# A change to a kernel

A Trainium2 kernel in Tile. Each change is traced through the code before it is run; then its result is given, and at the end why.

## The inputs

From the reference program:

~~~python
D_MODEL = 1024
BATCH = 1
SEQ = 2048
DEPTH = 1
N_MIXERS = 2
N_MEM = 256
MEM_HEADS = 4
MEM_HD = 64
SB_HEADS = 12
SB_HD = 64
SB_BLOCK = 128
HG_HEADS = 6
HG_DK = 128
HG_DV = 128
HG_CHUNK = 64
D_FF = 4 * D_MODEL
D_MIX = SB_HEADS * SB_HD + MEM_HEADS * MEM_HD
SB_PROJ = 3 * SB_HEADS * SB_HD + MEM_HEADS * MEM_HD
HG_PROJ = 2 * HG_HEADS * HG_DK + 2 * HG_HEADS * HG_DV + MEM_HEADS * MEM_HD
N_LAYERS_A = (DEPTH + N_MIXERS - 1) // N_MIXERS
N_LAYERS_B = (DEPTH + N_MIXERS - 2) // N_MIXERS
DN_ALPHA = (2 * DEPTH) ** 0.25
DN_BETA = (8 * DEPTH) ** -0.25
LN_EPS = 1e-5
RMS_EPS = 1e-6
kernel_name = "hybrid_stickbreak_hgrn2_memxattn_deepnorm"
_drawn_inputs = setup_inputs
def setup_inputs(seed: int = 0) -> dict:
    key = jax.random.key(seed)
    ks = jax.random.split(key, 16)
    d_hg = HG_HEADS * HG_DK
    nrm = jax.random.normal
    return {
        "x": nrm(ks[0], (BATCH, SEQ, D_MODEL), jnp.float32),
        "mem": nrm(ks[1], (BATCH, N_MEM, D_MODEL), jnp.float32),
        "w_in_sb": nrm(ks[2], (N_LAYERS_A, D_MODEL, SB_PROJ), jnp.float32) * D_MODEL ** -0.5,
        "w_in_hg": nrm(ks[3], (N_LAYERS_B, D_MODEL, HG_PROJ), jnp.float32) * D_MODEL ** -0.5,
        "w_mem_kv": nrm(ks[4], (DEPTH, D_MODEL, 2 * MEM_HEADS * MEM_HD), jnp.float32) * D_MODEL ** -0.5,
        "lower_bounds": 1.0 + 0.1 * nrm(ks[5], (DEPTH, d_hg), jnp.float32),
        "hg_norm_g": 1.0 + 0.05 * nrm(ks[6], (N_LAYERS_B, HG_HEADS * HG_DV), jnp.float32),
        "w_out": nrm(ks[7], (DEPTH, D_MIX, D_MODEL), jnp.float32) * (D_MIX ** -0.5 * DN_BETA),
        "ln_mix_g": 1.0 + 0.05 * nrm(ks[8], (DEPTH, D_MODEL), jnp.float32),
        "ln_mix_b": 0.02 * nrm(ks[9], (DEPTH, D_MODEL), jnp.float32),
        "w_up": nrm(ks[10], (DEPTH, D_MODEL, D_FF), jnp.float32) * D_MODEL ** -0.5,
        "w_down": nrm(ks[11], (DEPTH, D_FF, D_MODEL), jnp.float32) * (D_FF ** -0.5 * DN_BETA),
        "ln_ffn_g": 1.0 + 0.05 * nrm(ks[12], (DEPTH, D_MODEL), jnp.float32),
        "ln_ffn_b": 0.02 * nrm(ks[13], (DEPTH, D_MODEL), jnp.float32),
    }
def setup_inputs(seed=0):
    import zlib
    import numpy as np
    out = dict(_drawn_inputs(seed))
    spreads = {}
    factors = {'ln_mix_b': 2.728, 'ln_ffn_b': 2.755}
    for name, (base, spread) in spreads.items():
        noise = np.random.default_rng([zlib.crc32(name.encode()), seed]).standard_normal(out[name].shape)
        drawn = base * np.exp(spread * noise) if base else spread * noise
        out[name] = __import__('jax').numpy.asarray(drawn.astype(out[name].dtype))
    for name, factor in factors.items():
        out[name] = (out[name] * factor).astype(out[name].dtype)
    return out
~~~

## The kernel

This version passes the check below.

~~~python
import math
from contextlib import ExitStack, nullcontext
import concourse.bass as bass
import concourse.tile as tile
from concourse import mybir
from concourse.masks import make_identity
from concourse._compat import with_exitstack
F32 = mybir.dt.float32
F16 = mybir.dt.float16
BF16 = mybir.dt.bfloat16
AF = mybir.ActivationFunctionType
ALU = mybir.AluOpType
AX = mybir.AxisListType
P = 128
C = 512
HD = 64
ALPHA = 2.0 ** 0.25
EPS = 1e-5
SX = 2.0 ** 5
SW = 2.0 ** 11
SP = 2.0 ** 14
SH = 2.0 ** 2
SD = 2.0 ** 12
ISQ = 1.0 / SW
SCORE = HD ** -0.5 / (SX * SX)
ISSUE = mybir.DependencyInfo(mybir.DependencyClass.NoSync, mybir.DependencyReason.DATA)
MASKED = -(2.0 ** 66)
@with_exitstack
def trunk_layer(ctx: ExitStack, tc: tile.TileContext, x, mem, w_in, w_kv, w_out,
                g1, b1, w_up, w_down, g2, b2, out):
    nc = tc.nc
    V, A, G, T = nc.vector, nc.scalar, nc.gpsimd, nc.tensor
    S, D = x.shape
    KT = D // P
    NM = mem.shape[0]
    NMB = NM // P
    MF = w_kv.shape[1] // 2
    SBW = (w_in.shape[1] - MF) // 3
    NP = SBW // P
    MP = MF // P
    NKO = w_out.shape[0] // P
    FF = w_up.shape[1]
    NF = FF // P
    NT = S // P
    NC = S // C
    TB = C // P
    NH = D // C
    HB = KT // 2
    sb = ctx.enter_context(tc.tile_pool(name="sb", bufs=1))
    banks = ExitStack()
    pools = {}
    def open_banks(**bufs):
        banks.close()
        pools["ps"] = banks.enter_context(tc.tile_pool(name="ps", bufs=1, space=bass.MemoryType.PSUM))
        pools["bufs"] = bufs
    ctx.callback(banks.close)
    open_banks(z=3, pt=2, av=1, pj=2)
    dr = ctx.enter_context(tc.tile_pool(name="dr", bufs=1, space=bass.MemoryType.DRAM))
    DMA_ROWS = [(h, i) for h in range(2) for i in (0, 1, 2, 3)]
    DMA_DIAG = [(h, 3) for h in range(2)]
    DMA_MEM = [0, 1, 2, 3]
    BY_FIRST = ((1, 4, 7), (2,))
    BY_LAST = ((), ())
    FIRSTN = 2
    BUFS = dict(X=16, g=14, st=3, ws=4, et=5, be=3, p2=6, tt=2, pw=4, g2=1)
    def sbt(tag, shape, dt, name):
        return sb.tile(shape, dt, tag=tag, name=name, bufs=BUFS[tag])
    def pst(tag, name):
        return pools["ps"].tile([P, C], F32, tag=tag, name=name, bufs=pools["bufs"][tag])
    free_banks = [("pj",)]
    bank_i = [0]
    def pst_any(name):
        bank_i[0] += 1
        return pst(free_banks[0][bank_i[0] % len(free_banks[0])], name)
    idf = sb.tile([P, P], F32, name="idf")
    make_identity(nc, idf)
    idb = sb.tile([P, P], BF16, name="idb")
    make_identity(nc, idb)
    mask = sb.tile([P, P], BF16, name="mask")
    G.memset(mask, MASKED)
    G.affine_select(out=mask, in_=mask, pattern=[[1, P]], compare_op=ALU.is_ge, fill=0.0,
                    base=0, channel_multiplier=-1)
    zero = sb.tile([P, 1], F32, name="zero")
    V.memset(zero, 0.0)
    NCT = 3
    cts = []
    for i in range(NCT):
        ct = sb.tile([P, C + 1], F32, name=f"ct{i}")
        V.memset(ct[:, C:C + 1], 1.0)
        cts.append(ct)
    ct_i = [0]
    hot = [0]
    def split_w(w, src, scale, on_pool):
        if on_pool:
            V.tensor_scalar(src, src, scale, None, ALU.mult)
            V.tensor_copy(w[:, 0, :], src)
            G.tensor_tensor(w[:, 1, :], src, w[:, 0, :], ALU.subtract)
        else:
            A.activation(w[:, 0, :], src, AF.Copy, scale=scale)
            V.scalar_tensor_tensor(w[:, 1, :], src, scale, w[:, 0, :], ALU.mult, ALU.subtract)
        return w
    def early():
        return tc.high_priority() if hot[0] else nullcontext()
    def load_cols(w, c0, name, on_pool=True):
        s = sbt("st", [P, KT, P], F32, name + "s")
        with early():
            nc.sync.dma_start(s, w[:, c0:c0 + P].rearrange("(k p) f -> p k f", p=P))
            wt = split_w(sbt("ws", [P, 2, D], F16, name), s.rearrange("p k f -> p (k f)"), SW, on_pool)
        return wt.rearrange("p j (k f) -> p j k f", f=P)
    def load_cols2(w, c0, name):
        hi = sbt("ws", [P, KT, 2 * P], F16, name + "h")
        lo = sbt("ws", [P, KT, 2 * P], F16, name + "l")
        for i in range(2):
            ks = slice(i * HB, (i + 1) * HB)
            s = sbt("st", [P, HB, 2 * P], F32, f"{name}s{i}")
            with early():
                nc.sync.dma_start(s, w[i * HB * P:(i + 1) * HB * P, c0:c0 + 2 * P].rearrange("(k p) f -> p k f", p=P))
                V.tensor_scalar(s, s, SW, None, ALU.mult)
                V.tensor_copy(hi[:, ks, :], s)
                G.tensor_tensor(lo[:, ks, :], s, hi[:, ks, :], ALU.subtract)
        return hi, lo
    trail = []
    pace = {}
    def mark(ins, cost):
        trail.append(((trail[-1][0] if trail else 0.0) + cost, ins))
    def set_pace(total, lead):
        pace.clear()
        if trail and total:
            pace.update(marks=list(trail), total=total, lead=lead, done=0.0, at=0)
    def paced(ins, cost):
        if not pace:
            return
        marks = pace["marks"]
        want = (pace["done"] / pace["total"] - pace["lead"]) * marks[-1][0]
        pace["done"] += cost
        if want <= 0:
            return
        while pace["at"] + 1 < len(marks) and marks[pace["at"] + 1][0] <= want:
            pace["at"] += 1
        tc.add_manual_dep(ins.ins, marks[pace["at"]][1].ins.name, ISSUE, reason="paced")
    def split_ps(hi, lo, src, scale):
        with early():
            A.activation(hi, src, AF.Copy, scale=scale)
            V.scalar_tensor_tensor(lo, src, scale, hi, ALU.mult, ALU.subtract)
    xT = {}
    def make_xT(store, src_tiles, c, nm):
        for h in range(2):
            for j in range(2):
                t = sbt("X", [P, HB, C], F16, f"{nm}{j}{c}_{h}")
                for k in range(HB):
                    store[c, j, h * HB + k] = t[:, k, :]
            for k in range(h * HB, (h + 1) * HB):
                pt = pst("pt", f"xt{c}_{k}")
                for i in range(TB):
                    T.transpose(pt[:, i * P:(i + 1) * P], src_tiles[i][:, k * P:(k + 1) * P], idf)
                split_ps(store[c, 0, k], store[c, 1, k], pt, SX)
    def xs(store, c, j, k, sl=slice(0, C)):
        return store[c, j, k][:, sl]
    PASSES = ((0, 0), (0, 1), (1, 0))
    def stack_pairs(dst_a, dst_b, t):
        nc.sync.dma_start(dst_a[0:HD], t[0:HD, 0, :])
        nc.sync.dma_start(dst_a[HD:P], t[0:HD, 1, :])
        nc.sync.dma_start(dst_b[0:HD], t[HD:P, 0, :])
        nc.sync.dma_start(dst_b[HD:P], t[HD:P, 1, :])
    mT = []
    kvm = []
    def mem_load():
        kvm.append(sbt("g", [P, 2, 2 * MP * NM], F16, "kvm"))
        memt = []
        for m in range(NMB):
            t = sbt("st", [P, D], F32, f"mem{m}")
            nc.sync.dma_start(t, mem[m * P:(m + 1) * P, :])
            memt.append(t)
        mT.extend(sbt("ws", [P, KT, NM], F16, f"mT{j}") for j in range(2))
        for k2 in range(KT // 2):
            pt = pst("pt", f"mt{k2}")
            for kk in range(2):
                for m in range(NMB):
                    T.transpose(pt[:, kk * NM + m * P:kk * NM + (m + 1) * P],
                                memt[m][:, (2 * k2 + kk) * P:(2 * k2 + kk + 1) * P], idf)
            ptv = pt.rearrange("p (k m) -> p k m", m=NM)
            split_ps(mT[0][:, 2 * k2:2 * k2 + 2, :], mT[1][:, 2 * k2:2 * k2 + 2, :], ptv, SX)
    def km():
        return kvm[0][:, 0].rearrange("p (h m) -> p h m", m=NM)
    def vm():
        return kvm[0][:, 1].rearrange("p (m h j f) -> p m h j f", m=NMB, h=MP, j=2)
    def mem_keys(hp, wt):
        pp = pst_any(f"kmp{hp}")
        n = 0
        for k in range(KT):
            for a, b in PASSES:
                T.matmul(pp[:, :NM], lhsT=wt[:, a, k, :], rhs=mT[b][:, k, :], start=n == 0, stop=n == 3 * KT - 1)
                n += 1
        t = sbt("tt", [P, 2, C], F16, f"kmt{hp}")
        split_ps(t[:, 0, :NM], t[:, 1, :NM], pp[:, :NM], ISQ)
        stack_pairs(km()[:, 2 * hp, :], km()[:, 2 * hp + 1, :], t[:, :, :NM])
    def mem_values(hp, wt):
        pp = pst_any(f"vmp{hp}")
        for m in range(NMB):
            n = 0
            for k in range(KT):
                for a, b in PASSES:
                    T.matmul(pp[:, m * P:(m + 1) * P], lhsT=mT[b][:, k, m * P:(m + 1) * P], rhs=wt[:, a, k, :],
                             start=n == 0, stop=n == 3 * KT - 1)
                    n += 1
        ppv = pp[:, :NM].rearrange("p (m f) -> p m f", m=NMB)
        split_ps(vm()[:, :, hp, 0, :], vm()[:, :, hp, 1, :], ppv, ISQ)
    kv_work = [(mem_keys, hp, hp * P, f"wkm{hp}") for hp in range(MP)]
    kv_work += [(mem_values, hp, MF + hp * P, f"wvm{hp}") for hp in range(MP)]
    def mem_kv():
        mem_load()
        for fn, hp, c0, nm in kv_work:
            fn(hp, load_cols(w_kv, c0, nm))
            yield
    def load_x(c):
        xtile = []
        for i in range(c * TB, (c + 1) * TB):
            t = sbt("g", [P, D], F32, f"x{i}")
            nc.sync.dma_start(t, x[i * P:(i + 1) * P, :])
            xtile.append(t)
        make_xT(xT, xtile, c, "xT")
    def proj_cols(wt, c, name):
        pp = pst_any(name)
        n = 0
        for a, b in PASSES:
            for k in range(KT):
                mm = T.matmul(pp, lhsT=wt[:, a, k, :], rhs=xs(xT, c, b, k), start=n == 0, stop=n == 3 * KT - 1)
                if k == 0:
                    paced(mm, KT * C)
                n += 1
        return pp
    def q_chunk(wt, c, name):
        pp = proj_cols(wt, c, "p" + name)
        t = sbt("tt", [P, 2, C], F16, "t" + name)
        split_ps(t[:, 0, :], t[:, 1, :], pp, ISQ)
        q = sbt("g", [P, 4, C], F16, name)
        for h in range(2):
            for d in range(2):
                nc.sync.dma_start(q[d * HD:(d + 1) * HD, 2 * h:2 * h + 2, :], t[h * HD:(h + 1) * HD, :, :])
        return q
    mix = [dr.tile([TB, P, NKO, 2, P], F16, name=f"mix{c}") for c in range(NC)]
    def store_mix(av, c, ko, name):
        t = sbt("p2", [P, TB, 2, P], F16, name)
        avv = av.rearrange("p (t n) -> p t n", n=P)
        with tc.high_priority():
            split_ps(t[:, :, 0, :], t[:, :, 1, :], avv, 1.0 / SP)
        nc.sync.dma_start(mix[c][:, :, ko, :, :].rearrange("t p j n -> p t j n"), t)
    rows_done = [0]
    rows_by = [BY_FIRST]
    def weights_T(dst, w, name, by_dma):
        n = w.shape[1] // P
        if by_dma:
            t = sbt("p2", [P, 2 * TB, P], F16, name)
            src = w.rearrange("p (n s) -> p n s", s=P)
            to = t
        else:
            pt = pst("pt", "p" + name)
            for i in range(n):
                mark(T.transpose(pt[:, i * P:(i + 1) * P], w[:, i * P:(i + 1) * P], idf), 2 * P)
            src = pt.rearrange("p (n s) -> p n s", s=P)[:, :n, :]
            to = dst
        hi, lo = to[:, 0:2 * n:2, :], to[:, 1:2 * n:2, :]
        if by_dma:
            r = rows_done[0] % 8
            rows_done[0] += 1
            if r in rows_by[0][0]:
                V.tensor_copy(hi, src)
            else:
                A.activation(hi, src, AF.Copy)
            (G if r in rows_by[0][1] else V).tensor_tensor(lo, src, hi, ALU.subtract)
        else:
            split_ps(hi, lo, src, 1.0)
        if by_dma:
            nc.sync.dma_start(dst[:, :2 * n, :], t[:, :2 * n, :].rearrange("p n s -> p (n s)"), transpose=True)
    def av_step(av, vv, pT, i0, first, last):
        for n, (a, b) in enumerate(PASSES):
            for h in range(2):
                mark(T.matmul(av[h * HD:(h + 1) * HD, i0 * P:].rearrange("p (t n) -> p t n", n=P), lhsT=vv(h, a),
                              rhs=pT(h, b)[:, i0:, :], start=first and n == 0, stop=last and n == 2), (C - i0 * P) / 2)
    def mem_attend():
        for hp in range(MP):
            wt = load_cols(w_in, 3 * SBW + hp * P, f"wqm{hp}")
            for c in range(NC):
                q = q_chunk(wt, c, f"qm{hp}_{c}")
                pT = sbt("pw", [P, TB, 2 * TB, P], F16, f"pm{hp}_{c}")
                for i in range(TB):
                    z = pst_any(f"zm{hp}_{c}_{i}")
                    for h in range(2):
                        for j in range(2):
                            T.matmul(z[:, h * NM:(h + 1) * NM], lhsT=q[:, 2 * h + j, i * P:(i + 1) * P],
                                     rhs=km()[:, 2 * hp + h, :], start=j == 0, stop=j == 1)
                    zv = z.rearrange("p (h m) -> p h m", h=2)
                    mx = sb.tile([P, 2], F32, name="mx", bufs=4)
                    V.tensor_reduce(mx, zv, axis=AX.X, op=ALU.max)
                    nmx = sb.tile([P, 2], F32, name="nmx", bufs=4)
                    V.tensor_scalar(nmx, mx, -SCORE, None, ALU.mult)
                    e = sbt("et", [P, C + 1], F32, f"em{hp}_{c}_{i}")
                    sm = sb.tile([P, 2], F32, name="sm", bufs=4)
                    for h in range(2):
                        A.activation(e[:, h * NM:(h + 1) * NM], zv[:, h, :], AF.Exp, bias=nmx[:, h:h + 1],
                                     scale=SCORE, accum_out=sm[:, h:h + 1])
                    rs = sb.tile([P, 2], F32, name="rs", bufs=4)
                    V.reciprocal(rs, sm)
                    for h in range(2):
                        V.tensor_scalar(e[:, h * NM:(h + 1) * NM], e[:, h * NM:(h + 1) * NM], rs[:, h:h + 1], SP,
                                        ALU.mult, ALU.mult)
                    weights_T(pT[:, i], e[:, :C], f"w{hp}_{c}_{i}", i in DMA_MEM)
                av = pst_any(f"avm{hp}_{c}")
                for m in range(NMB):
                    av_step(av, lambda h, j: vm()[:, m, hp, j, h * HD:(h + 1) * HD],
                            lambda h, j: pT[:, :, 2 * (h * NMB + m) + j, :], 0, m == 0, m == NMB - 1)
                store_mix(av, c, NP + hp, f"mm{hp}_{c}")
                yield
    kk, qq, vv = {}, {}, {}
    def proj_v(g):
        w = load_cols2(w_in, 2 * SBW + 2 * g * P, f"wv{g}")
        for c in range(NC):
            if c % 2 == 0:
                for ip in range(2):
                    vv[2 * g + ip, c // 2] = sbt("g", [P, 2 * TB, 2, P], F16, f"v{2 * g + ip}_{c}")
            for i2 in range(TB // 2):
                pp = pst_any(f"vp{g}_{c}_{i2}")
                for ii in range(2):
                    i = 2 * i2 + ii
                    n = 0
                    for a, b in PASSES:
                        for k in range(KT):
                            mm = T.matmul(pp[:, ii * 2 * P:(ii + 1) * 2 * P],
                                          lhsT=xs(xT, c, b, k, slice(i * P, (i + 1) * P)), rhs=w[a][:, k, :],
                                          start=n == 0, stop=n == 3 * KT - 1)
                            if k == 0:
                                paced(mm, KT * 2 * P)
                            n += 1
                ppv = pp.rearrange("p (t q f) -> p t q f", t=2, q=2)
                i = (c % 2) * TB + 2 * i2
                for ip in range(2):
                    vt = vv[2 * g + ip, c // 2]
                    split_ps(vt[:, i:i + 2, 0, :], vt[:, i:i + 2, 1, :], ppv[:, :, ip, :], ISQ)
                yield
    def proj_qk(p):
        wk = load_cols(w_in, SBW + p * P, f"wk{p}")
        wq = load_cols(w_in, p * P, f"wq{p}")
        kk[p] = [sbt("g", [P, S], F16, f"k{p}_{h}") for h in range(2)]
        for c in range(NC):
            pp = proj_cols(wk, c, f"kp{p}_{c}")
            t = sbt("tt", [P, 2, C], F16, f"kt{p}_{c}")
            split_ps(t[:, 0, :], t[:, 1, :], pp, ISQ)
            stack_pairs(kk[p][0][:, c * C:(c + 1) * C], kk[p][1][:, c * C:(c + 1) * C], t)
            yield
            qq[p, c] = q_chunk(wq, c, f"q{p}_{c}")
            yield
    def attend(p, c):
        if True:
            av = pst("av", f"av{p}_{c}")
            carry = None
            for pc in range(c, -1, -1):
                diag = pc == c
                pT = [sbt("pw", [P, TB, 2 * TB, P], F16, f"w{p}_{c}_{pc}_{h}") for h in range(2)]
                came, carry = carry, sb.tile([P, 2 * TB], F32, name="carry", bufs=3)
                for h in range(2):
                    for i in range(TB):
                        W = (i + 1) * P if diag else C
                        nm = f"{p}_{c}_{pc}_{i}_{h}"
                        z = pst("z", "z" + nm)
                        for j in range(2):
                            mark(T.matmul(z[:, :W], lhsT=qq[p, c][:, 2 * h + j, i * P:(i + 1) * P],
                                          rhs=kk[p][h][:, pc * C:pc * C + W], start=j == 0,
                                          stop=j == 1 and not diag), W)
                        if diag:
                            T.matmul(z[:, W - P:W], lhsT=idb, rhs=mask, start=False, stop=True)
                        ct = cts[ct_i[0] % NCT]
                        ct_i[0] += 1
                        A.activation(ct[:, C - W:C], z[:, :W], AF.Sigmoid, scale=-SCORE)
                        be = sbt("be", [P, C], F32, "b" + nm)
                        A.activation(be[:, :W], z[:, :W], AF.Sigmoid, scale=SCORE)
                        et = sbt("et", [P, C + 1], F32, "e" + nm)
                        init = SP if diag else came[:, h * TB + i:h * TB + i + 1]
                        V.tensor_tensor_scan(et[:, W::-1], ct[:, C:(C - W - 1 if W < C else None):-1],
                                             zero[:, 0:1].broadcast_to([P, W + 1]), init, ALU.mult, ALU.add)
                        if pc > 0:
                            V.tensor_copy(carry[:, h * TB + i:h * TB + i + 1], et[:, 0:1])
                        G.tensor_tensor(et[:, 1:W + 1], be[:, :W], et[:, 1:W + 1], ALU.mult)
                        weights_T(pT[h][:, i], et[:, 1:W + 1], "t" + nm,
                                  (h, i) in (DMA_DIAG if diag else DMA_ROWS))
                for sblk in range(TB):
                    vt = vv[p, pc // 2]
                    sv = (pc % 2) * TB + sblk
                    av_step(av, lambda h, j: vt[:, sv, j, h * HD:(h + 1) * HD], lambda h, j: pT[h][:, :, 2 * sblk + j, :],
                            sblk if diag else 0, diag and sblk == 0, pc == 0 and sblk == TB - 1)
            store_mix(av, c, p, f"m{p}_{c}")
    gb = {}
    def load_gb(g, b, tiles):
        for nm, t, k in (("g", g, 0), ("b", b, 1)):
            for n in range(NH):
                gb[nm, n] = tiles[n][k]
                nc.sync.dma_start(gb[nm, n], t[n * C:(n + 1) * C].rearrange("(o d) -> o d", o=1).broadcast_to([P, C]))
    def ln_stats(mv, r, name):
        st = sb.tile([P, NH, 6], F32, name="lnst", bufs=3)
        for n in range(NH):
            V.bn_stats(st[:, n, :], r[:, n * C:(n + 1) * C])
        V.bn_aggr(mv, st)
    def ln_rstd(mv, n, eps):
        ve = sb.tile([P, TB], F32, name="lnve", bufs=4)[:, :n]
        V.tensor_scalar(ve, mv[:, :, 1], eps, None, ALU.add)
        sd = sb.tile([P, TB], F32, name="lnsd", bufs=4)[:, :n]
        A.activation(sd, ve, AF.Sqrt)
        rs = sb.tile([P, TB], F32, name="lnrs", bufs=4)[:, :n]
        V.reciprocal(rs, sd)
        t = sb.tile([P, TB], F32, name="lnt", bufs=4)[:, :n]
        V.tensor_tensor(t, rs, rs, ALU.mult)
        V.tensor_tensor(t, t, ve, ALU.mult)
        V.tensor_scalar(t, t, -0.5, 1.5, ALU.mult, ALU.add)
        V.tensor_tensor(rs, rs, t, ALU.mult)
        return rs
    def ln_apply(r, mean, rstd, late):
        nb = sb.tile([P, 1], F32, name="lnnb", bufs=4)
        V.tensor_scalar(nb, mean, rstd, -1.0, ALU.mult, ALU.mult)
        A.activation(r, r, AF.Identity, bias=nb, scale=rstd)
        for n in range(NH):
            sl = r[:, n * C:(n + 1) * C]
            G.tensor_tensor(sl, sl, gb["g", n], ALU.mult)
            (G if late > n else V).tensor_tensor(sl, sl, gb["b", n], ALU.add)
    wo = []
    def load_wout():
        for k in range(NKO):
            s = sbt("st", [P, D], F32, f"wo{k}s")
            nc.sync.dma_start(s, w_out[k * P:(k + 1) * P, :])
            w = sbt("X", [P, 2, D], F16, f"wo{k}")
            wo.append(split_w(w, s, SW, True))
    acc = {}
    x1 = dr.tile([NT, P, D], F32, name="x1")
    def out_proj_load(tb):
        c, i = divmod(tb, TB)
        mt = sbt("ws", [P, NKO, 2, P], F16, f"mx{tb}")
        nc.sync.dma_start(mt, mix[c][i])
        acc[tb] = sbt("X" if tb < NT // 2 else "g", [P, D], F32, f"acc{tb}")
        nc.sync.dma_start(acc[tb], x[tb * P:(tb + 1) * P, :])
        return mt
    def out_proj(c, loaded=None):
        mv = sb.tile([P, TB, 2], F32, name="mv", bufs=2)
        for i in range(TB):
            tb = c * TB + i
            mt = loaded[i] if loaded else out_proj_load(tb)
            a = acc[tb]
            for n in range(NH):
                pp = pst_any(f"op{tb}_{n}")
                m = 0
                for ka, kb in PASSES:
                    for k in range(NKO):
                        mm = T.matmul(pp, lhsT=mt[:, k, ka, :], rhs=wo[k][:, kb, n * C:(n + 1) * C],
                                      start=m == 0, stop=m == 3 * NKO - 1)
                        if k == 0:
                            paced(mm, NKO * C)
                        m += 1
                sl = a[:, n * C:(n + 1) * C]
                with early():
                    V.scalar_tensor_tensor(sl, sl, ALPHA * SX * SW, pp, ALU.mult, ALU.add)
            ln_stats(mv[:, i, :], a, f"s{tb}")
            yield
        rs = ln_rstd(mv, TB, EPS * (SX * SW) ** 2)
        for i in range(TB):
            tb = c * TB + i
            ln_apply(acc[tb], mv[:, i, 0:1], rs[:, i:i + 1], 0)
            if tb >= NT // 2:
                nc.sync.dma_start(x1[tb], acc[tb])
    GROUP = 2
    LEAD = 0.1
    LEAD2 = -0.1
    NFP = FF // (2 * P)
    A11, A12, A22, S1, S2, S3, S4 = range(7)
    B11, B21, B22, T1, T2, T3, T4 = range(7)
    A21, B12 = S1, T1
    def split_sb(hi, lo, src, scale):
        with early():
            A.activation(hi, src, AF.Copy, scale=scale)
            V.scalar_tensor_tensor(lo, src, scale, hi, ALU.mult, ALU.subtract)
    def left_operands(half, rows, bank, tiles):
        c0, c1 = 2 * half, 2 * half + 1
        for n, s in enumerate((A11, S2, S1, A12, S3, A22, S4)):
            nm = f"op{half}_{s}"
            if n % 2:
                tiles[s] = sbt("pw", [P, TB, 2 * HB, P], F16, nm)
            else:
                tiles[s] = [sbt("g", [P, TB, HB, P], F16, f"{nm}_{j}") for j in range(2)]
        def put(s, i, src):
            if isinstance(tiles[s], list):
                pt = pst(bank, f"ot{half}_{s}_{i}")
                for k in range(HB):
                    T.transpose(pt[:, k * P:(k + 1) * P], src[:, k * P:(k + 1) * P], idf)
                split_ps(tiles[s][0][:, i], tiles[s][1][:, i], pt.rearrange("p (k n) -> p k n", n=P), SX)
                return
            t = sbt("p2", [P, 2, C], F16, f"ot{half}_{s}_{i}")
            split_sb(t[:, 0], t[:, 1], src, SX)
            with early():
                nc.sync.dma_start(tiles[s][:, i], t.rearrange("p j c -> p (j c)"), transpose=True)
        for i in range(TB):
            a0, a1 = rows(c0, i), rows(c1, i)
            tmp = [sbt(tag, [P, C], F32, f"os{half}_{i}_{n}") for n, tag in enumerate(("be", "et", "be", "et"))]
            put(A11, i, a0[:, :C])
            with early():
                V.tensor_tensor(tmp[0], a1[:, :C], a1[:, C:], ALU.add)
                V.tensor_tensor(tmp[1], tmp[0], a0[:, :C], ALU.subtract)
            put(S2, i, tmp[1])
            put(S1, i, tmp[0])
            put(A12, i, a0[:, C:])
            with early():
                G.tensor_tensor(tmp[2], a0[:, :C], a1[:, :C], ALU.subtract)
            put(S3, i, tmp[2])
            put(A22, i, a1[:, C:])
            with early():
                G.tensor_tensor(tmp[3], a0[:, C:], tmp[1], ALU.subtract)
            put(S4, i, tmp[3])
            yield
    def operand(tiles, s, j, k):
        return tiles[s][j][:, :, k, :] if isinstance(tiles[s], list) else tiles[s][:, :, j * HB + k, :]
    def right_sums(b11, b12, b21, b22, view, name):
        def diff(x, y, n):
            t = view(sbt("p2", [P, C], F32, f"t{n}_{name}"))
            G.tensor_tensor(t, x, y, ALU.subtract)
            return t
        t1 = diff(b12, b11, 1)
        t2 = diff(b22, t1, 2)
        t3 = diff(b22, b12, 3)
        t4 = diff(b21, t2, 4)
        return t1, t2, t3, t4
    def up(half, fp, ops, hl, wr, g, plain):
        nm = f"{half}_{fp}"
        raw = []
        for i in range(2):
            t = sbt("st", [P, HB, 2 * P], F32, f"wu{nm}_{i}")
            nc.sync.dma_start(t, w_up[i * HB * P:(i + 1) * HB * P, fp * 2 * P:(fp + 1) * 2 * P]
                              .rearrange("(k p) f -> p k f", p=P))
            raw.append(t)
        b11, b12 = raw[0][:, :, :P], raw[0][:, :, P:]
        b21, b22 = raw[1][:, :, :P], raw[1][:, :, P:]
        t1, t2, t3, t4 = right_sums(b11, b12, b21, b22, lambda t: t.rearrange("p (k f) -> p k f", f=P), nm)
        def right(*srcs):
            n = len(srcs)
            t = sbt("ws" if n == 2 else "p2", [P, n, 2, HB, P], F16, f"rt{nm}")
            for i, s in enumerate(srcs):
                split_sb(t[:, i, 0], t[:, i, 1], s, SW)
            return [t[:, i] for i in range(n)]
        r11, rt2 = right(b11, t2)
        rt1, r21 = right(t1, b21)
        rt3, rt4 = right(t3, t4)
        r22, = right(b22)
        def prod(bank, s, r, start):
            bv = bank.rearrange("p (t n) -> p t n", n=P)
            n = 0
            for a, b in PASSES:
                for k in range(HB):
                    T.matmul(bv, lhsT=r[:, a, k, :], rhs=operand(ops, s, b, k), start=start and n == 0,
                             stop=n == 3 * HB - 1, skip_group_check=not start)
                    n += 1
        def activate(t, s, src=None):
            A.activation(t, t if src is None else src, AF.Relu, scale=math.sqrt(SH) / (SX * SW))
            if s is not None:
                A.activation(hl[s][:, g, 0, :], t, AF.Square)
            A.activation(t, t, AF.Square)
            if s is not None:
                V.tensor_tensor(hl[s][:, g, 1, :], t, hl[s][:, g, 0, :], ALU.subtract)
        def put(s, t):
            split_sb(hl[s][:, g, 0, :], hl[s][:, g, 1, :], t, 1.0)
        def sums(h11, h12, h21, h22):
            s1 = sbt("be", [P, C], F32, f"s1_{nm}")
            V.tensor_tensor(s1, h21, h22, ALU.add)
            put(S1, s1)
            s2 = sbt("et", [P, C], F32, f"s2_{nm}")
            V.tensor_tensor(s2, s1, h11, ALU.subtract)
            put(S2, s2)
            V.tensor_tensor(h21, h11, h21, ALU.subtract)
            put(S3, h21)
            V.tensor_tensor(h12, h12, s2, ALU.subtract)
            put(S4, h12)
        ba = pst("bk", f"upa{nm}")
        bb = pst("bk", f"upb{nm}")
        bc = pst("bk", f"upc{nm}")
        prod(ba, A11, r11, True)
        u1 = sbt("be", [P, C], F32, f"u1_{nm}")
        A.activation(u1, ba, AF.Copy)
        prod(bb, S2, rt2, True)
        u2 = sbt("et", [P, C], F32, f"u2_{nm}")
        V.tensor_tensor(u2, bb, u1, ALU.add)
        prod(bc, S1, rt1, True)
        prod(ba, A12, r21, False)
        h11 = sbt("be", [P, C], F32, f"r_{nm}")
        activate(h11, A11, ba)
        prod(bb, S3, rt3, False)
        u3 = sbt("et", [P, C], F32, f"u3_{nm}")
        V.tensor_tensor(u3, bb, u1, ALU.add)
        V.tensor_tensor(u3, bc, u3, ALU.add)
        prod(bb, A22, rt4, False)
        V.tensor_tensor(u1, bb, u1, ALU.add)
        prod(bc, S4, r22, False)
        V.tensor_tensor(u2, bc, u2, ALU.add)
        activate(u3, A22)
        activate(u1, A21 if plain else None)
        activate(u2, A12)
        if not plain:
            sums(h11, u2, u1, u3)
        rows = []
        for f in range(2 * fp, 2 * fp + 2):
            t = sbt("st", [P, D], F32, f"wd{nm}_{f}")
            nc.sync.dma_start(t, w_down[f * P:(f + 1) * P, :])
            rows.append(t)
        b11, b12, b21, b22 = (r[:, n * C:(n + 1) * C] for r in rows for n in range(2))
        ts = (b12,) if plain else right_sums(b11, b12, b21, b22, lambda t: t, "d" + nm)
        for s, t in zip((B11, B21, B22, T1, T2, T3, T4), (b11, b21, b22) + ts):
            split_sb(wr[s][:, g, 0, :], wr[s][:, g, 1, :], t, SD)
    def down(half, n, hl, wr, first, plain):
        c0, c1 = 2 * half, 2 * half + 1
        done = []
        def prod(i, bank, s, r, start):
            m = 0
            for g in range(n):
                for a, b in PASSES:
                    mm = T.matmul(bank, lhsT=hl[s][:, g, a, i * P:(i + 1) * P], rhs=wr[r][:, g, b, :],
                                  start=start and m == 0, stop=m == 3 * n - 1, skip_group_check=not start)
                    if plain and start and m == 0 and len(done) > 3:
                        tc.add_manual_dep(mm.ins, done[-4].ins.name, ISSUE, reason="bank by bank")
                    m += 1
            done.append(mm)
        def add(i, c, h, t, u):
            sl = acc[c * TB + i][:, h * C:(h + 1) * C]
            if first:
                V.scalar_tensor_tensor(sl, sl, ALPHA * SH * SD, t, ALU.mult, ALU.add)
            else:
                V.tensor_tensor(sl, sl, t, ALU.add)
            if u is not None:
                G.tensor_tensor(sl, sl, u, ALU.add)
        if plain:
            for i in range(TB):
                for c, ak in ((c0, (A11, A12)), (c1, (A21, A22))):
                    for h, bk in enumerate(((B11, B21), (B12, B22))):
                        bank = pst("bk", f"dn{half}_{i}_{c}_{h}")
                        prod(i, bank, ak[0], bk[0], True)
                        prod(i, bank, ak[1], bk[1], False)
                        add(i, c, h, bank, None)
                yield
            return
        for i0 in range(0, TB, 2):
            u1 = {}
            for i in (i0, i0 + 1):
                ba = pst("bk", f"dna{half}_{i}")
                prod(i, ba, A11, B11, True)
                u1[i] = sbt("tt", [P, C], F32, f"v1_{half}_{i}")
                A.activation(u1[i], ba, AF.Copy)
                prod(i, ba, A12, B21, False)
                add(i, c0, 0, ba, None)
            for i in (i0, i0 + 1):
                nm = f"{half}_{i}"
                bb = pst("bk", f"dnb{nm}")
                bc = pst("bk", f"dnc{nm}")
                prod(i, bb, S2, T2, True)
                u2 = sbt("et", [P, C], F32, f"v2_{nm}")
                V.tensor_tensor(u2, bb, u1[i], ALU.add)
                prod(i, bc, S1, T1, True)
                prod(i, bb, S3, T3, False)
                u3 = sbt("be", [P, C], F32, f"v3_{nm}")
                V.tensor_tensor(u3, bb, u1[i], ALU.add)
                add(i, c1, 1, bc, u3)
                prod(i, bc, S4, B22, False)
                add(i, c0, 1, bc, u2)
                prod(i, bb, A22, T4, False)
                add(i, c1, 0, bb, u1[i])
            yield
            yield
    def finish(tbs):
        n = len(tbs)
        mv = sb.tile([P, 2, 2], F32, name="mv2", bufs=3)[:, :n]
        for j, tb in enumerate(tbs):
            ln_stats(mv[:, j, :], acc[tb], f"f{tb}")
        rs = ln_rstd(mv, n, EPS * (SH * SD) ** 2)
        for j, tb in enumerate(tbs):
            a = acc[tb]
            if tb < NT // 2 or tb % TB < TB - 1:
                ln_apply(a, mv[:, j, 0:1], rs[:, j:j + 1], 2 if tb < NT // 2 else 1)
                nc.sync.dma_start(out[tb * P:(tb + 1) * P, :], a)
                continue
            for h in range(NH):
                sl = a[:, h * C:(h + 1) * C]
                V.scalar_tensor_tensor(sl, sl, mv[:, j, 0:1], gb["g", h], ALU.subtract, ALU.mult)
                V.scalar_tensor_tensor(sl, sl, rs[:, j:j + 1], gb["b", h], ALU.mult, ALU.add)
                nc.sync.dma_start(out[tb * P:(tb + 1) * P, h * C:(h + 1) * C], sl)
    def fill(units, n):
        while n > 0 and units:
            try:
                next(units[0])
                n -= 1
            except StopIteration:
                units.pop(0)
    UNIT = 3 * KT * C
    last = [NP - 2, NP - 1]
    DQ = 1
    LEAD1 = 0.3
    gens = {f"q{p}": proj_qk(p) for p in range(NP)}
    gens.update({f"v{g}": proj_v(g) for g in range(NP // 2)})
    gens["kv"] = mem_kv()
    gens["mem"] = mem_attend()
    PLAN = ((("q1", 8), ("v1", 4)), (("v1", 4), ("q2", 8)), (("q3", 8), ("v2", 4)),
            (("v2", 4), ("kv", 4), ("mem", 8), ("q4", 2 * DQ), ("q5", 2 * DQ)))
    def work(plan, lead):
        hot[0] = 1
        set_pace(sum(n for k, n in plan) * UNIT, lead)
        for k, n in plan:
            fill([gens[k]], n)
        pace.clear()
        hot[0] = 0
    load_x(0)
    for p in range(NP - 2):
        trail.clear()
        for c in range(NC):
            if p == 0:
                if c > 0:
                    hot[0] = 1
                    load_x(c)
                fill([gens["v0"]], 2)
                fill([gens["q0"]], 2)
                hot[0] = 0
            attend(p, c)
        work(PLAN[p], LEAD)
    gbt = [sbt("ws", [P, D], F32, f"gb1_{n}") for n in range(NH)]
    load_gb(g1, b1, [(t[:, :C], t[:, C:]) for t in gbt])
    load_wout()
    rows_by[0] = BY_LAST
    trail.clear()
    for c in range(NC):
        if c >= DQ:
            work([(f"q{p}", 2) for p in last], LEAD1)
        for p in last:
            attend(p, c)
    hot[0] = 1
    set_pace((NC - 1) * TB * NH * 3 * NKO * C, LEAD2)
    for c in range(NC - 1):
        fill([out_proj(c)], 99)
    pace.clear()
    loaded = [out_proj_load((NC - 1) * TB + i) for i in range(TB)]
    ops = {}
    fill([left_operands(0, lambda c, i: acc[c * TB + i], "pt", ops)], 99)
    hot[0] = 0
    free_banks[0] = ("pj", "z")
    fill([out_proj(NC - 1, loaded)], 99)
    open_banks(bk=8)
    gtt = sbt("g2", [P, C], F32, "gb2")
    def x1_rows(c, i):
        t = sbt("st", [P, D], F32, f"xr{c}_{i}")
        nc.sync.dma_start(t, x1[c * TB + i])
        return t
    for half in range(NC // 2):
        if half == 0:
            load_gb(g2, b2, [(cts[0][:, :C], cts[1][:, :C]), (cts[2][:, :C], gtt)])
        for f0 in range(0, NFP, GROUP):
            fps = range(f0, min(f0 + GROUP, NFP))
            hl = [sbt("X", [P, GROUP, 2, C], F16, f"hl{half}_{f0}_{s}") for s in range(7)]
            wr = [sbt("g", [P, GROUP, 2, C], F16, f"wr{half}_{f0}_{s}") for s in range(7)]
            last = fps[-1] == NFP - 1
            for g, fp in enumerate(fps):
                up(half, fp, ops, hl, wr, g, last)
                if half > 0 and fp == 0:
                    for tb in range(2 * half * TB, 2 * (half + 1) * TB):
                        if tb % 2 == 0:
                            finish([tb - 2 * TB, tb - 2 * TB + 1])
                        acc[tb] = sbt("X", [P, D], F32, f"acc{tb}")
                        nc.sync.dma_start(acc[tb], x1[tb])
            work = down(half, len(fps), hl, wr, f0 == 0, last)
            behind = None
            if last and half + 1 < NC // 2:
                ops = {}
                behind = left_operands(half + 1, x1_rows, "bk", ops)
            for i, _ in enumerate(work):
                if behind:
                    next(behind)
                elif last:
                    with tc.high_priority():
                        finish([(2 * half + 1) * TB + i, 2 * half * TB + i])
            if behind:
                fill([behind], 99)
_INS = ['x', 'mem', 'w_in_sb', 'w_mem_kv', 'w_out', 'ln_mix_g', 'ln_mix_b', 'w_up', 'w_down', 'ln_ffn_g', 'ln_ffn_b']
_OUTS = [((1, 2048, 1024), 'float32')]
def kernel(**inputs):
    import numpy as _np
    import concourse.bacc as _bacc
    import concourse.tile as _tile
    from concourse import mybir as _mybir
    from concourse.bass_utils import run_bass_kernel_spmd as _run
    nc = _bacc.Bacc("TRN2", target_bir_lowering=False, num_devices=1, dynamic_dma_scratch_size=1024)
    arrays, args = {}, []
    for name in _INS:
        a = _np.ascontiguousarray(inputs[name])
        arrays[f"in_{name}_dram"] = a
        args.append(nc.dram_tensor(f"in_{name}_dram", a.shape, _mybir.dt.from_np(a.dtype), kind="ExternalInput").ap())
    for i, (shape, dtype) in enumerate(_OUTS):
        dt = _mybir.dt.from_np(_np.dtype(dtype))
        args.append(nc.dram_tensor(f"out_{i}_dram", shape, dt, kind="ExternalOutput").ap())
    with _tile.TileContext(nc, schedule_with_timeline_sim=True) as tc:
        trunk_layer(tc, *[a[0] for a in args])
    r = _run(nc, [arrays], core_ids=[0])
    got = tuple(r.results[0][f"out_{i}_dram"] for i in range(len(_OUTS)))
    return got[0]
~~~

## The check

Each version is built for the chip and then run in the instruction-level simulator with its race detector on. The run must end, and the outputs must be finite and agree with the reference within bounds. A version can fail by a data race, a semaphore race, a deadlock, NaN or inf, wrong values, a read of memory that it has not written, or a refusal by the build. The simulator fills memory that was never written with NaN and refuses most reads of bytes that still belong to an earlier tile. Tile gives a tile its slot at its first write; tiles of one tag take their slots in the order in which the code first writes them, while other ready work may be reordered; a deadlock over slots is found when the kernel is built. The race detector takes semaphore waits and drains, with what follows from them, as order. Queue order serves between TensorE's matmuls and transposes, except in the row-tile case below; on another engine it does not order a compute instruction's write after an earlier compute instruction's read, whatever the distance. It also counts as data races, when nothing orders them, two engines on one PSUM bank and 32-partition quadrant, reads included; two matmuls from different row tiles of one tiling mode into one bank and quadrant; and two Pool instructions in which different Q7 cores both read or both write the same 16 partitions, the cores being counted from each operand's start partition. A wait on an engine's compute instruction covers its earlier compute instructions. Most reads of SBUF or PSUM bytes last written under another tensor's name are refused, padding included.

## Change 1, to the kernel above

~~~diff
--- before.py
+++ after.py
@@ -1,5 +1,6 @@
 import math
 from contextlib import ExitStack, nullcontext
+from itertools import chain
 import concourse.bass as bass
 import concourse.tile as tile
 from concourse import mybir
@@ -284,7 +285,7 @@
                 q = q_chunk(wt, c, f"qm{hp}_{c}")
                 pT = sbt("pw", [P, TB, 2 * TB, P], F16, f"pm{hp}_{c}")
                 for i in range(TB):
-                    z = pst_any(f"zm{hp}_{c}_{i}")
+                    z = pst("z", f"zm{hp}_{c}_{i}")
                     for h in range(2):
                         for j in range(2):
                             T.matmul(z[:, h * NM:(h + 1) * NM], lhsT=q[:, 2 * h + j, i * P:(i + 1) * P],
@@ -697,8 +698,10 @@
     gens.update({f"v{g}": proj_v(g) for g in range(NP // 2)})
     gens["kv"] = mem_kv()
     gens["mem"] = mem_attend()
-    PLAN = ((("q1", 8), ("v1", 4)), (("v1", 4), ("q2", 8)), (("q3", 8), ("v2", 4)),
-            (("v2", 4), ("kv", 4), ("mem", 8), ("q4", 2 * DQ), ("q5", 2 * DQ)))
+    MEMAT = {(p, c): 1 for p in (2, 3) for c in range(NC)}
+    MEMHOT = 0
+    PLAN = ((("q1", 8), ("kv", 4)), (("v1", 8), ("q2", 8)), (("q3", 8), ("v2", 4)),
+            (("v2", 4), ("q4", 2 * DQ), ("q5", 2 * DQ)))
     def work(plan, lead):
         hot[0] = 1
         set_pace(sum(n for k, n in plan) * UNIT, lead)
@@ -717,6 +720,9 @@
                 fill([gens["v0"]], 2)
                 fill([gens["q0"]], 2)
                 hot[0] = 0
+            hot[0] = MEMHOT
+            fill([gens["mem"]], MEMAT.get((p, c), 0))
+            hot[0] = 0
             attend(p, c)
         work(PLAN[p], LEAD)
     gbt = [sbt("ws", [P, D], F32, f"gb1_{n}") for n in range(NH)]
~~~

### Trace

1. Hunks in order.
 - Import: `chain` is added and no shown line uses it.
 - `mem_attend`: score bank `z` moves from `pst_any` (tag `pj`, 2 banks) to tag `z` (3 banks).
 - `PLAN`: `kv` moves to the end of pass 0, all eight `v1` units to pass 1, and `mem` leaves the plan. `MEMAT` and `MEMHOT = 0` are added.
 - Main loop: one `mem` unit runs before each `attend(p, c)` for p = 2, 3. Tags touched include `g`, `ws`, `st`, `tt`, `pw`, `et`, `p2`, `pj`, `pt`, `z`.

2. Are all units delivered before use? NP = 6, NC = 4.
 - `proj_qk` yields 8 times, and q1, q2, q3 each get 8.
 - `proj_v` yields 4*2 = 8. v1 gets 8 before p=2, which reads `vv[2, *]`. v2 gets 4+4 before p=4.
 - `mem_kv` yields 4 times (2 keys, 2 values), and the fourth `next` has already run `mem_values(1)`. So `kvm` is full after pass 0, and `km()` first reads it at p=2, c=0.
 - `mem_attend` yields 2*4 = 8 and `MEMAT` holds 8 entries. The last unit (hp=1, c=3) runs at p=3, c=3, so `mix[c]` slots NP and NP+1 are stored before `out_proj`. Every producer comes first.

3. Tag `g` (14 slots), live tiles in code order.
 - After PLAN[0]: v pair 1 (2), k1 (2), q1 (4), kvm (1) = 9.
 - After PLAN[1]: v1 (4), k2 (2), q2 (4), kvm (1) = 11. At p=2 one memory `q` makes 12.
 - PLAN[2]: v pair 3 (2), kvm (1), q3's six, v2's first two = 11. At p=3 one memory `q` makes 12.
 - PLAN[3]: kvm has no later reader; 4 v tiles, 4 k and 2 q make 10.
 - The count never reaches 14 with a later reader holding a slot, so no cycle forms here.

4. Tag `ws` (4 slots). Can the long-lived `wt` of `mem_attend` block?
 - PLAN[0]: wk1 and wq1 end before mT (2) plus one rotating kv weight.
 - p=2: `wqm0` lives alone across four chunks, since `attend` takes no `ws`.
 - PLAN[2]: wk3 and wq3, then v2's hi and lo, which stay. p=3: `wqm1` is a third.
 - PLAN[3]: wk4, wq4, wk5, wq5 come after v2 and `wqm1` end. `gbt` then waits for these as before: the readers that free them take no new `ws` tile, so they proceed.

5. PSUM. Does `z` shared with `attend` cycle? A memory `z` holds two groups closed one after the other, is read by `V.tensor_reduce` and two `AF.Exp`, and is released before `attend` needs anything from it. The memory `av` takes one `pj`, after the projection's `pj` was drained by `split_ps`. The total stays 3+2+1+2 = 8 banks.

6. Two engines on one memory `z` bank: the reduce on VectorE feeds `nmx`, which is the bias of each exp, so ScalarE reads follow it by data. The matmuls that reuse the bank wait for the tile's release. The group `start` at h=1 clears the bank's written bits, but h=0's group has already stopped and only its data is read. That closes the bank question.

7. Tags `pw` (4), `et` (5), `p2` (6), `tt` (2): each memory unit takes one `pT`, four `e` and five `p2` (four rows and one `store_mix`), all finished inside the unit. `attend` then takes two `pw` per pc. `e` is `[P, C+1]` and only columns 0..511 are written and read (`e[:, :C]`), so the pad column is not exposed.

8. Pacing: `pace` is empty during `attend`, so `paced` returns at once for the memory projection. `av_step` now adds memory matmuls to `trail`. Later paced matmuls depend on these, which lie earlier in the code and on the same engine. Can such an edge invert? `set_pace` copies marks made before the work starts, so every edge points backwards.

9. `rows_done` now interleaves differently, so rows pick other engines for copy and subtract. Operands are SBUF F32 and F16 over 128 partitions, legal on GpSimd, and the Pool and Vector forms compute the same difference. The tile `t` receives all 8 slots either way, hi at even and lo at odd.

10. `hot[0] = MEMHOT` leaves 0, and p=0 resets it before as well. That changes priority only. xT is live until the last projections, so the memory queries at p=2, 3 read valid tiles. `X` is reused only by `load_wout`, later in code.

11. Weighing: no fault found. The riskiest new access is the long hold of `kvm` and `wqm*` across attention passes. It is closed by the counts of 12 of 14 `g` and 3 of 4 `ws`. The small remaining risk is in scheduling that is not printed. The forecast is a pass.

Verdict before the run: it passes the check (chance of passing: 92 in 100).

### Result

The version passed the check.

## Why change 1 passed

A near version deadlocked:

~~~text
DeadlockException: Deadlock detected!
Tile wkm1s_818 (needed by I-819, InstDMACopy from kernel.py::108) is waiting for a slot of tag 'st' of pool 'sb' (bufs=3); all of that tag's slots are held by mem0_357, mem1_359, wkm0s_391.
Tile mT0_361 (needed by I-368, InstActivation from kernel.py::144) is waiting for a slot of tag 'ws' of pool 'sb' (bufs=4); all of that tag's slots are held by wk0_279, wq0_285, wv0h_157, wv0l_158.
Tile mt2_377 (needed by I-378, InstMatmult from kernel.py::180) is waiting for a slot of tag 'pt' of pool 'ps' (bufs=2); all of that tag's slots are held by mt0_363, mt1_370.
[cut]
~~~

From that version to this one:

~~~diff
--- before.py
+++ after.py
@@ -697,8 +697,9 @@
     gens = {f"q{p}": proj_qk(p) for p in range(NP)}
     gens.update({f"v{g}": proj_v(g) for g in range(NP // 2)})
-    gens["mem"] = chain(mem_kv(), mem_attend())
-    MEMAT = {(p, c): 1 for p in (0, 1, 2) for c in range(NC)}
+    gens["kv"] = mem_kv()
+    gens["mem"] = mem_attend()
+    MEMAT = {(p, c): 1 for p in (2, 3) for c in range(NC)}
     MEMHOT = 0
-    PLAN = ((("q1", 8), ("v1", 4)), (("v1", 4), ("q2", 8)), (("q3", 8), ("v2", 4)),
+    PLAN = ((("q1", 8), ("kv", 4)), (("v1", 8), ("q2", 8)), (("q3", 8), ("v2", 4)),
             (("v2", 4), ("q4", 2 * DQ), ("q5", 2 * DQ)))
     def work(plan, lead):
~~~

The memory work could most easily have broken on tag `ws` (`ws=4`). `mem_load` writes two `mT` tiles there, and each `load_cols` in `mem_kv` adds one. `("q1", 8), ("kv", 4)` starts `mem_kv` only in `work(PLAN[0])`, after all 8 units of `v0`, `q0` and `q1`. Every reader of their weights then stands earlier in the code.

The near version put `mem_kv` in the chained `mem` generator, with `MEMAT` entries from (0, 0). There `v0` and `q0` had run 2 of 8 units each. The message shows all four `ws` slots held by `wk0`, `wq0`, `wv0h`, `wv0l`, with `mT0` waiting. The splits into `mT` could not drain `mt0` and `mt1`, so `mt2` waited for `pt`, and `mem0` and `mem1` stayed in `st`. The likely closing edge, since the message is cut: `load_x(1)` needs `pt` after `mt2` in code order, and the later chunks of `proj_v` and `proj_qk`, which free the weights, need its xT.

The deciding rule is that one tag's tiles take slots in code order of first write; the check's text states it and the message fits it. `MEMAT` at p = 2 and 3 also starts memory attention only after `kvm` is complete.

On a chip. No chip run of this version is shown, and a pass in the simulator leaves that open.

The trace in hindsight. The forecast was right. Step 4 decided it: in PLAN[0] "wk1 and wq1 end before mT (2) plus one rotating kv weight", which is what the near version lacked. Step 2 supports it: all four `mem_kv` units finish in pass 0. The `g` counts of 9, 11, 12, 11, 12 and 10 recount correctly, and so do five `p2` tiles per memory unit.

Step 10 is false in "`X` is reused only by `load_wout`": `out_proj_load` (tb below 8) and the `hl` tiles also take `X`, all later than the memory queries, so its conclusion stands.

Step 11 ranks the long hold of `kvm` and `wqm*` first; the near run points to `mT` against unfinished weights. The pass settles its doubt about unprinted scheduling.

To carry over. When a generator is moved earlier among suspended ones, list for each tag the tiles whose last reader is still unissued at that point, and, where the moved work has to wait for a slot that one of them holds, check that the readers which free it need no slot queued behind the moved work, PSUM tags such as `pt` included.
